# A change to a kernel

A Trainium2 kernel in raw Bass. Each change is traced through the code before it is run; then its result is given, and at the end why.

## The inputs

From the reference program:

~~~python
D_MODEL = 1024
BATCH = 1
SEQ = 512
DEPTH = 2
CHUNK = 128
A_HEADS = 4
A_HEAD_DIM = D_MODEL // 8
A_WIDTH = A_HEADS * A_HEAD_DIM
POOL_WINDOWS = (2, 4, 8, 16)
POOL_GROUPS = len(POOL_WINDOWS)
POOL_DIM = D_MODEL // 8
B_WIDTH = POOL_GROUPS * POOL_DIM
MIX_WIDTH = A_WIDTH + B_WIDTH
IN_WIDTH = 2 * A_WIDTH + B_WIDTH
CONV_DIM = D_MODEL
CONV_WIDTH = 31
FFN_DIM = ((8 * D_MODEL // 3 + 127) // 128) * 128
FFN_CONV_WIDTH = 3
DEEPNORM_ALPHA = (2 * DEPTH) ** 0.25
DEEPNORM_BETA = (8 * DEPTH) ** -0.25
ADA_INIT = 0.5
LN_EPS = 1e-5
N_EVEN = (DEPTH + 1) // 2
N_ODD = DEPTH // 2
_first_inputs = first_inputs
_narrow_inputs = first_inputs
GRID_W = 64
CTX_LEN = 256
HEAD_DIM = 64
MIX_WIDTH_2 = D_MODEL
A_HEADS_2 = MIX_WIDTH_2 // (2 * HEAD_DIM)
A_WIDTH_2 = A_HEADS_2 * HEAD_DIM
DECAY_LORA = 64
ICLR_LORA = 64
GATE_LORA = 128
B_HEADS = MIX_WIDTH_2 // (2 * HEAD_DIM)
B_KV_HEADS = 2
WINDOW = 128
BLOCK = 128
C_HEADS = MIX_WIDTH_2 // (2 * HEAD_DIM)
NA_KH = 8
def setup_inputs(seed=0):
    out = dict(first_inputs(seed))
    for name, value in second_inputs(seed + 1).items():
        if name != "x":
            out[name + "_2"] = value
    return out
def setup_inputs(seed=0):
    import zlib
    import numpy as np
    out = dict(_drawn_inputs(seed))
    spreads = {}
    factors = {'g_post_mix_2': 2.832,
     'g_post_ff_2': 2.887,
     'a_w2_2': 8.0,
     'a_a0_2': 5.018,
     'a_gn_w_2': 4.969,
     'a_gn_b_2': 8.0,
     'b_sink_2': 8.0,
     'c_rpb_2': 5.148,
     'd_q_gain_2': 8.0,
     'd_k_gain_2': 8.0}
    for name, (base, spread) in spreads.items():
        noise = np.random.default_rng([zlib.crc32(name.encode()), seed]).standard_normal(out[name].shape)
        drawn = base * np.exp(spread * noise) if base else spread * noise
        out[name] = __import__('jax').numpy.asarray(drawn.astype(out[name].dtype))
    for name, factor in factors.items():
        out[name] = (out[name] * factor).astype(out[name].dtype)
    return out
~~~

## The kernel

This version passes the check below. Parts that the changes do not touch are left out, as marked.

~~~python
from contextlib import contextmanager
import numpy as np
import concourse.bass as bass
from concourse import mybir
ALU = mybir.AluOpType
ACT = mybir.ActivationFunctionType
AX_X = mybir.AxisListType.X
F32 = mybir.dt.float32
F32R = mybir.dt.float32r
U8 = mybir.dt.uint8
P = 128
D = 1024
DK = D // P
SEQ, CTX = 512, 256
TOK = CTX + SEQ
LAT = slice(CTX, TOK)
CTX_T, LAT_T = CTX // P, SEQ // P
TOK_T = CTX_T + LAT_T
BANK = 512
# ... lines 20 to 24 left out
GN_EPS = 64e-5
# ... lines 26 to 31 left out
HD = 64
GRID_W = 64
NEG_INF = -1e30
ATTN_SCALE = HD ** -0.5
CH = 64
NCH = TOK // CH
CTX_CH = CTX // CH
CW = CH + 1
DECAY = float(np.exp(-0.5))
LEVELS = 6
# ... lines 42 to 44 left out
PIECES = 2
SIDE_BANK = 7
NROT = 7
# ... lines 48 to 85 left out
class WeightStream:
    def __init__(self, nc, drams, vectors):
# ... lines 88 to 92 left out
        self.hi_buf = nc.alloc_sbuf_tensor("weight_hi", [P, PIECES, PIECE], F32R)
        self.lo_buf = nc.alloc_sbuf_tensor("weight_lo", [P, PIECES, PIECE], F32R)
# ... lines 95 to 145 left out
        self.first_piece, self.slot, self.before = {}, [], []
# ... lines 147 to 160 left out
    def load(self, sp, name=None):
# ... lines 162 to 173 left out
        _, n, width = self.blocks[i]
        block = self.ring[:, i % RING, 0:n].rearrange("p (k n) -> p k n", n=width)
        raw = block[:, :, at:at + P] if kind == "columns" else block[:, at:at + 2, :]
        width = P if kind == "columns" else width
        n = raw.shape[1] * width
        at = self.slot[p]
        flat = [x[:, 0:n] for x in self.third_buf] if at == PIECES else [x[:, at, 0:n] for x in (self.hi_buf, self.lo_buf)]
# ... lines 181 to 269 left out
        self.engine, self.sem, self.n = engine, sem, 0
# ... lines 271 to 274 left out
def build(nc, dram, out_dram, debug=None):
    psum = nc.alloc_psum_tensor("banks", [P, NBANK * BANK], F32)
    ps = [psum[:, i * BANK:(i + 1) * BANK] for i in range(NBANK)]
# ... lines 278 to 283 left out
    def sb(name, shape, dt=F32):
        return nc.alloc_sbuf_tensor(unique(name), shape, dt)
    def sem(name):
        return nc.alloc_semaphore(unique(name))
# ... lines 288 to 294 left out
        if debug is None or name not in debug:
# ... lines 296 to 305 left out
    head_ones = sb("head_ones", [P, P])
# ... lines 307 to 313 left out
    resid = sb("residual", [P, TOK_T, D])
# ... lines 315 to 361 left out
        for b, (_, _, _, width) in enumerate(dict(MAIN)[host]):
# ... lines 363 to 476 left out
            loaded, made, silu_done = sem("loaded"), sem("memset"), sem("silu_done")
# ... lines 478 to 611 left out
            loaded, mm_done, evac = sem("loaded"), sem("mm_done"), sem("evacuated")
            chained, var_ready, root_ready = sem("vector_step"), sem("var_ready"), sem("root_ready")
            inv_ready, centred = sem("inv_ready"), sem("centred")
# ... lines 615 to 707 left out
            var_ready, root_ready, inv_ready, centred = sem("var_ready"), sem("root_ready"), sem("inv_ready"), sem("centred")
# ... lines 709 to 856 left out
                    loaded, centre, chained = sem("loaded"), sem("centre_tap"), sem("vector_step")
# ... lines 858 to 917 left out
            mixT = sb("mixT", [P, DK, SEQ])
# ... lines 919 to 936 left out
                loaded, v_done, evac = sem("loaded"), sem("v_done"), sem("evacuated")
                chained, var_ready, root_ready, zeroed = sem("vector_step"), sem("var_ready"), sem("root_ready"), sem("zeroed")
# ... lines 939 to 1095 left out
    def conformer_mixer(hT, affine, out_stage):
        HALF = CONV_W // 2
        MEAN_BANK = 0
        with stage():
# ... lines 1100 to 1108 left out
                loaded, zeroed, mm_done, evac = sem("loaded"), sem("zeroed"), sem("mm_done"), sem("evacuated")
# ... lines 1110 to 1204 left out
            with stage():
# ... lines 1206 to 1208 left out
                loaded, centred, squared = sem("loaded"), sem("centred"), sem("squared")
                chained, var_ready, root_ready, normed, applied = sem("vector_step"), sem("var_ready"), sem("root_ready"), sem("normed"), sem("silu_done")
# ... lines 1211 to 1253 left out
    CTXS, HALVES = slice(0, CTX), (slice(0, BANK), slice(BANK, TOK))
    SHIFT, SCALE, GATE, FF_SHIFT, FF_SCALE, FF_GATE = (i * DK for i in range(6))
    parked = nc.dram_tensor("parked_residual", (P, TOK_T * D), F32, kind="Internal").ap()
# ... lines 1257 to 1279 left out
            self.squared, self.inverted = sem("squared"), sem("inverted")
# ... lines 1281 to 1365 left out
    def flat_of(x):
        return x[:].rearrange("p a b -> p (a b)")
    def out_product_rms_stage(name, left, tiles, gates, bring_back=None, store=False):
        T = len(tiles)
        pieces = sum(nk // 2 for _, nk, _, _ in dict(MAIN)[name])
        with stage():
# ... lines 1372 to 1379 left out
            mm_done, copied, squared = sem("mm_done"), sem("copied"), sem("squared")
            root_ready, chained, gated, added = sem("root_ready"), sem("vector_step"), sem("times_gate"), sem("added")
            brought = sem("residual_back")
            spilled, gate_landed = sem("gate_spilled"), sem("gate_row_landed")
            first = weights.at["pe"]
            with nc.Block() as block:
# ... lines 1386 to 1403 left out
                def _(act):
                    for p in range(pieces // 2 + 1):
                        weights.hi(act, left.share(p))
                    for i in range(T):
                        act.wait_ge(mm_done, i + 1)
                        to = product[:, i, 0:BANK]
# ... lines 1410 to 1532 left out
    def qkv_stage(qk_name, v_name, hT, raw, n_q, vtok, q_segs, q_scale=1.0, then=None, features_of=None, beside=None):
# ... lines 1534 to 1540 left out
        with stage():
# ... lines 1542 to 1544 left out
            N = n_q + n_k
            n_copies = sum(len(segs_of(j)) for j in range(N))
            with nc.Block() as block:
# ... lines 1548 to 1569 left out
                def _(act):
# ... lines 1571 to 1575 left out
                    for j in range(N + (0 if wide else 1)):
# ... lines 1577 to 1580 left out
                        for s in segs_of(j):
# ... lines 1582 to 1586 left out
                            else:
                                to = raw[:, j, s] if j < N else v_feat[:, s]
# ... lines 1589 to 1613 left out
    def norm_rope_stage(raw, n_q, q_cols):
# ... lines 1615 to 1626 left out
        LAT_BANK = {n_q: 5, n_q + 1: 6, 0: 1, 1: 2, 2: 3, 3: 4}
        CTX_BANK = {n_q: 7, n_q + 1: 0}
# ... lines 1629 to 1631 left out
        with stage():
# ... lines 1633 to 1637 left out
            loaded, squared, summed, mean_ready, root_ready = sem("loaded"), sem("squared"), sem("summed"), sem("mean_ready"), sem("root_ready")
            inv_ready, spread, normed, rotated = sem("inv_ready"), sem("inverse_spread"), sem("normed"), sem("rotated")
            with_cos, chained, added = sem("times_cos"), sem("vector_step"), sem("added")
            with nc.Block() as block:
# ... lines 1642 to 1658 left out
                def _(pe):
# ... lines 1660 to 1667 left out
                    def spread_inverse(j):
                        for t in tiles_of(j):
                            at = column[(j, t)]
                            to = ps[CTX_BANK[j]][:, t * P:(t + 1) * P] if t < CTX_T else ps[LAT_BANK[j]][:, (t - CTX_T) * P:(t - CTX_T + 1) * P]
# ... lines 1672 to 1690 left out
                def _(dve):
# ... lines 1692 to 1698 left out
                    def norm(j):
                        col = gain[:, 0:1] if j < n_q else gain[:, 1:2]
# ... lines 1701 to 1730 left out
    def rope_stage(raw):
        n = raw.shape[1]
        with stage():
            turn, cos, sin = sb("turn", [P, P]), sb("cos", [P, SEQ]), sb("sin", [P, SEQ])
            part = sb("turned_part", [P, 2, SEQ])
            loaded, mm_done, turned, chained, added = sem("loaded"), sem("mm_done"), sem("turned"), sem("vector_step"), sem("added")
# ... lines 1737 to 1761 left out
    def attention_stage(raw, k_tile, v_of, vtok, mixT, mix_at, jobs, mix_base=0, sink=None, mask=None, bias=None, park=False, mix_free=None):
# ... lines 1763 to 1775 left out
        with stage():
# ... lines 1777 to 1791 left out
            parked_done, chained = sem("residual_parked"), sem("vector_step")
# ... lines 1793 to 1972 left out
    def windowed_attention(raw, vtok, mixT, mix_free):
        jobs = [(t, None, None) for t in range(CTX_T)]
# ... lines 1975 to 1978 left out
    def odd_mixer():
        jobs = [(CTX_T + n, LAT, None) for n in range(LAT_T)]
        mixT = sb("mixT", [P, DK, SEQ])
# ... lines 1982 to 1998 left out
    R_MU, R_W0, R_A0, R_KK, R_KA, R_RK, R_GW, R_GB = 0, 30, 38, 46, 50, 54, 58, 62
    R_COLS = 66
    def shifted_products_stage(hosts, hT, dests, mu_tiles, rcols, raw, lora, parked_from, park, stored_tile, tables, rotate):
# ... lines 2002 to 2004 left out
        with stage():
            keep = sb("mu_keep", [P, 15])
            copied, chained, shifted = sem("copied"), sem("vector_step"), sem("shifted")
# ... lines 2008 to 2012 left out
            with nc.Block() as block:
                @block.sync
                def _(sp):
                    for dst, table in zip(tables, ("rope_turn", "rope_cos", "rope_sin")):
                        sp.dma_start(dst, dram[table]).then_inc(tables_loaded, 16)
# ... lines 2018 to 2043 left out
                def _(act):
                    def park_tile(j):
                        act.wait_ge(shifted, j + 1)
                        at = (j - parked_from) * TOK
                        act.dma_start(park[:, at:at + TOK], dests[j]).then_inc(stored_tile, 16)
                    weights.hi(act)
                    for j in range(J):
# ... lines 2051 to 2055 left out
                        for s, seg in enumerate((CTXS, LAT)):
                            nc.scalar.copy(raw[:, j % 2, seg], ps[use_of(j, s) % NROT][:, 0:seg.stop - seg.start]).then_inc(copied, 1)
# ... lines 2058 to 2098 left out
    parked_rkv = nc.dram_tensor("parked_rkv", (P, 6 * TOK), F32, kind="Internal").ap()
    def even_mixer(mixT):
        flat2 = flat_of(gate_rows)
        with stage():
            rcols = sb("recurrence_columns", [P, R_COLS])
            lora = sb("lora", [P, 3, TOK])
            r, k, v = (sb(n, [P, 2, TOK]) for n in ("r", "k", "v"))
            with stage():
                raw_b, v_b = sb("qk_b", [P, 6, TOK]), sb("v_b", [P, TOK_T, P])
                rkv_parked = sem("second_half_parked")
                with stage():
                    hT = hT_pair(TOK)
                    loaded = sem("loaded")
                    def load_columns(sp):
                        sp.dma_start(rcols[:], dram["r_cols"]).then_inc(loaded, 16)
                    def columns_loaded(sp):
                        sp.wait_ge(loaded, 16)
                    buffers = (flat2[:, 0:D], flat_of(mixT).rearrange("p (t d) -> p t d", d=D),
                               flat_of(raw_b)[:, 0:4 * BANK].rearrange("p (b n) -> p b n", n=BANK))
                    qkv_stage("b_qk", "b_v", hT, raw_b, 4, v_b, [CTXS, LAT], q_scale=ATTN_SCALE, then="lora", beside=(load_columns, columns_loaded),
                              features_of=lambda: RowFeatures(0, SHIFT, SCALE, all_tiles, hT, "b_qk", 0, buffers))
                    raw = flat2[:, 0:2 * TOK].rearrange("p (b n) -> p b n", b=2)
                    tables = [mixT[:, 6, SEQ:SEQ + P], mixT[:, 6, 0:SEQ], mixT[:, 7, 0:SEQ]]
                    part = mixT[:, 4:6, 0:SEQ]
                    later = mixT[:, 0:6, :]
                    tiles_of = lambda half: [4 * x + 2 * half + j for x in range(3) for j in range(2)]
                    shifted_products_stage(
                        ("lora", "rkv0", "rkv1"), hT,
                        [lora[:, j, :] for j in range(3)] + [x[:, j, :] for x in (r, k, v) for j in range(2)] + [later[:, j, :] for j in range(6)],
                        [12, 13, 14] + tiles_of(0) + tiles_of(1), rcols, raw, [lora[:, j, :] for j in range(3)], 9, parked_rkv, rkv_parked,
                        tables, (raw_b, (*tables, part)))
                windowed_attention(raw_b, v_b, mixT, (rkv_parked, 16 * 6))
            dump("battn", mixT[:, 4:8, :])
            recurrence(rcols, lora, r, k, v, mixT)
    def recurrence(rcols, lora, r, k, v, mixT):
        flat, flat2 = flat_of(resid), flat_of(gate_rows)
        with stage():
            kk = sb("kk", [P, 2, TOK])
            iclr, kdir = sb("iclr_then_b", [P, 4, TOK]), sb("k_dir", [P, 4, TOK])
            run = sb("running_decay", [P, 4, NCH * CW])
            gam = sb("chunk_decay", [P, 2, 4, NCH])
            y = sb("y", [P, 2, TOK])
# ... lines 2141 to 2151 stand in the diff
        return last
    def spread_to_features(banks, by_token):
        for t in all_tiles:
            to = banks[t // 4][:, (t % 4) * P:(t % 4 + 1) * P]
# ... lines 2156 to 2183 stand in the diff
                    sp.dma_start(w2[:], dram["w2"][half]).then_inc(loaded, 16)
                    sp.dma_start(a2[:], dram["a2"][half]).then_inc(loaded, 16)
                    sp.dma_start(reset[:], dram["reset"].partition_broadcast(P)).then_inc(loaded, 16)
                    if masks is not None:
                        before, by_feature, unit, _ = masks
                        sp.dma_start(level_f32, dram["level_masks"]).then_inc(masks_loaded, 16)
                        sp.dma_start(before[:], dram["mask_before"]).then_inc(masks_loaded, 16)
# ... lines 2191 to 2237 stand in the diff
                        d, f = divmod(i, 2)
# ... lines 2239 to 2253 stand in the diff
                                             scale=col(R_KA, f0 + f)).then_inc(kdir_begun, 1)
                    act.wait_ge(tots, 1)
                    nc.scalar.activation(gam[:, 0, :, :], gam[:, 1, :, :], ACT.Exp, scale=-DECAY).then_inc(gam_made, 1)
# ... lines 2257 to 2310 stand in the diff
            squares = [(f, h) for f in range(2) for h in range(2)]
            def area(base, at, n=2):
                return base[:, at * 256:(at + n) * 256]
            def by_pair(x):
                return x.rearrange("p (j m n) -> p j m n", j=4, m=2)
            def by_head(x):
                return x.rearrange("p (h d n) -> p h d n", h=2, d=2)
            def by_slot(x):
                return x.rearrange("p (s n) -> p s n", n=CH)
            def slot(h, j):
                return 4 * h + j
            ar_flat = [area(flat, 2 * i) for i in range(3)]
            AR_IN = [by_pair(x) for x in ar_flat]
            bk_flat = [area(flat, 6 + 2 * i) for i in range(2)]
            BK = [by_pair(x) for x in bk_flat]
            bkt_flat = [area(flat, 10 + 2 * i) for i in range(3)]
            BKT = [by_slot(x) for x in bkt_flat]
            UV = [by_slot(area(flat, 16 + 2 * i)) for i in range(3)]
            AK = [by_slot(area(flat, 22)), by_slot(sb("masked_ak", [P, 2 * 256])[:])]
            G = [by_head(area(flat2, i, 1)) for i in range(3)]
            g_flat = [area(flat2, i, 1).rearrange("p (h n) -> p h n", h=2) for i in range(3)]
# ... lines 2332 to 2334 left out
            RR = sb("masked_r_products", [P, 3, 8, CH])
            xt = sb("x_t", [P, 2, 2 * 256])
            XT = [xt[:, i, :].rearrange("p (r m s n) -> p r m s n", r=2, m=2, s=2) for i in range(2)]
            v_now = sb("v_of_chunk", [P, 2, 2, CH])
            e = sb("decay_factors", [P, 2, 3, 4, CH])
            before, mask_H, unit, level = masks
# ... lines 2341 to 2351 left out
            def chunk(d, c):
                return c if d == 0 else (CTX_CH - 1 - c if c < CTX_CH else NCH + CTX_CH - 1 - c)
# ... lines 2354 to 2371 left out
            with nc.Block() as block:
                @block.sync
                def _(sp):
                    if k_next is not None:
                        sp.dma_start(flat_of(k_next), parked_rkv[:, 2 * TOK:4 * TOK]).then_inc(k_loaded, 16)
                        sp.wait_ge(k_loaded, 16)
                @block.gpsimd
                def _(pool):
                    def decay_bk(c):
                        if c >= 2:
                            pool.wait_ge(bkt_made, c - 1)
                        for src, places in ((bb, slice(1, 3)), (kdir, slice(0, 4, 3))):
                            for d in range(2):
                                js = slice(2 * d, 2 * d + 2)
                                to = bk_flat[c % 2][:, d * 4 * CH:(d + 1) * 4 * CH].rearrange("p (a n) -> p a n", a=4)[:, places, :]
                                pool.wait_ge(e_made, 6 * c + 3 * d + 3)
                                nc.gpsimd.tensor_tensor(to, src[:, js, tokens(d, c)], e[:, c % 2, 2, js, :], ALU.mult).then_inc(bk_decayed, 1)
# ... lines 2389 to 2403 left out
                def _(act):
                    R = run[:].rearrange("p i (c w) -> p i c w", w=CW)
                    def factors(c, d):
# ... lines 2407 to 2411 left out
                        for k, (lo, sign) in enumerate((((0, -DECAY), (1, -DECAY), (1, DECAY)), ((1, -DECAY), (0, -DECAY), (0, DECAY)))[d]):
                            nc.scalar.activation(e[:, c % 2, k, js, :], R[:, js, chunk(d, c), lo:lo + CH], ACT.Exp, scale=sign).then_inc(e_made, 1)
                    def start_inverse(c):
                        if c >= 3:
                            act.wait_ge(u_made, c - 2)
                        nc.scalar.copy(G[c % 3].rearrange("p h d n -> p (h d) n"), unit[:].unsqueeze(1).broadcast_to([P, 4, CH])).then_inc(g_init, 1)
                    def copy_xt(c, l):
                        act.wait_ge(xt_made[c % 2], 5 * (c // 2) + l)
                        nc.scalar.copy(xt[:, c % 2, :].rearrange("p (f n) -> p f n", f=2), pair(c, X_AT, 4 * CH)).then_inc(xt_copied[c % 2], 1)
# ... lines 2421 to 2425 left out
                    def copy_v(c):
# ... lines 2427 to 2429 left out
                        for f in range(2):
                            to = UV[c % 3][half[f]].rearrange("p (h d f) n -> p d h f n", h=2, d=2)[:, :, :, f, :]
                            nc.scalar.copy(to, v_out[half[f]].rearrange("p (d h n) -> p d h n", d=2, h=2)).then_inc(v_copied, 1)
                    def copy_u(c):
                        act.wait_ge(u_made, c + 1)
                        for f in range(2):
                            to = in_b_half(UV[c % 3], f).rearrange("p (a f) n -> p a f n", f=2)[:, :, f, :]
# ... lines 2437 to 2561 left out
                def _(pe):
# ... lines 2563 to 2682 left out
                    for q in range(-3, NCH):
# ... lines 2684 to 2709 left out
                            t(now, 5)
                        if has_new:
                            t(new, 2)
                            b_k_turned(new)
                            v_turned(new)
                        if has_now:
                            g_x(now, 5)
                        if has_new:
                            g_x(new, 2)
                        if has_now:
                            z_from_chunk(now)
                        if coming < NCH:
                            a(coming)
                        if has_new:
                            x(new, 3)
                            t(new, 3)
                        if coming < NCH:
                            main_products(coming, 0)
                        if has_now:
                            z_from_state(now)
                        if coming < NCH:
# ... lines 2731 to 2737 stand in the diff
        with stage():
            g2 = sb("g2", [P, 2 * P])
            brought = sem("brought_back")
            by_token = sb("inverse_by_token", [P, 2, 2 * TOK_T])
            loaded, mean_mm, centred, squared, var_sums, var_ready, root_ready, gate_mm, chained, inv_ready, spread = (sem(n) for n in (
                "loaded", "mean_product", "centred", "squared", "var_sums", "var_ready", "root_ready", "gate_product", "vector_step",
                "inverse_ready", "inverse_spread"))
            with nc.Block() as block:
# ... lines 2746 to 2758 stand in the diff
                        nc.tensor.matmul(ps[i][:, 0:s.stop - s.start], head_ones[:], y[:, f, s], start=True, stop=True).then_inc(mean_mm, 1)
                    for f in range(2):
                        pe.wait_ge(squared, 2 * f + 2)
                        sums_by_token(ps[6 + f], inv[:, f, :]).then_inc(var_sums, 1)
                    def gate_products(f0):
                        for i in (2 * f0, 2 * f0 + 1):
                            f, s = jobs[i]
                            nc.tensor.matmul(ps[i][:, 0:s.stop - s.start], g2[:, f * P:(f + 1) * P], lora[:, 2, s], start=True, stop=True).then_inc(gate_mm, 1)
                    pe.wait_ge(loaded, 16)
                    gate_products(0)
                    for f in range(2):
                        pe.wait_ge(inv_ready, f + 1)
                        if f == 1:
                            pe.wait_ge(var_ready, 2)
                        spread_to_features(ps[4 + 2 * f:6 + 2 * f], by_token[:, f, :]).then_inc(spread, 1)
                    gate_products(1)
                @block.scalar
                def _(act):
                    for i, (f, s) in enumerate(jobs):
                        act.wait_ge(centred, i + 1)
                        nc.scalar.activation(inv[:, f, s], y[:, f, s], ACT.Square).then_inc(squared, 1)
                    for f in range(2):
                        act.wait_ge(var_ready, f + 1)
                        nc.scalar.activation(by_token[:, f, :], by_token[:, f, :], ACT.Sqrt).then_inc(root_ready, 1)
                @block.vector
                def _(dve):
                    step = Chain(dve, chained)
                    for i, (f, s) in enumerate(jobs):
                        dve.wait_ge(mean_mm, i + 1)
                        nc.vector.scalar_tensor_tensor(out=y[:, f, s], in0=ps[i][:, 0:s.stop - s.start], scalar=-1.0 / HD, in1=y[:, f, s],
                                                       op0=ALU.mult, op1=ALU.add).then_inc(centred, 1)
                    for f in range(2):
                        dve.wait_ge(var_sums, f + 1)
                        nc.vector.tensor_scalar(by_token[:, f, :], ps[6 + f][:, 0:2 * TOK_T], 1.0 / HD, GN_EPS, ALU.mult, ALU.add).then_inc(var_ready, 1)
                    for f in range(2):
                        dve.wait_ge(root_ready, f + 1)
                        nc.vector.reciprocal(by_token[:, f, :], by_token[:, f, :]).then_inc(inv_ready, 1)
                    dve.wait_ge(centred, 4)
                    for i, (f, s) in enumerate(jobs):
# ... lines 2798 to 2800 left out
                        step(nc.vector.scalar_tensor_tensor(out=y[:, f, s], in0=y[:, f, s], scalar=rcols[:, R_GW + f0 + f:R_GW + f0 + f + 1],
                                                            in1=mixT[:, f0 + f, s], op0=ALU.mult, op1=ALU.add))
                        dve.wait_ge(gate_mm, i + 1)
                        nc.vector.scalar_tensor_tensor(out=mixT[:, f0 + f, s], in0=y[:, f, s], scalar=rcols[:, R_GB + f0 + f:R_GB + f0 + f + 1],
                                                       in1=ps[i][:, 0:n], op0=ALU.add, op1=ALU.mult)
    def second_block():
        for layer in range(DEPTH):
            tiles = all_tiles if layer == 0 else lat_tiles
            streams = 2 if layer == 0 else 1
            with stage():
                bring = None
                if layer == 0:
                    mixT = sb("mixT", [P, DK, TOK])
# ... lines 2814 to 2817 left out
                    def bring(pool, first, pieces, brought):
                        nc.gpsimd.dma_start(flat_of(resid)[:, 0:CTX_T * D], parked[:, 0:CTX_T * D]).then_inc(brought, 16)
                else:
                    mixT, left = odd_mixer()
# ... lines 2822 to 2904 left out
def second_constants():
# ... lines 2906 to 2910 left out
    col = (t % GRID_W).astype(np.float32)[:, None] * inv_freq.astype(np.float32)
# ... lines 2912 to 2926 left out
    earlier = (i[None, :] < i[:, None])
    both = np.stack([earlier, earlier.T])
# ... lines 2929 to 2993 left out
def kernel(**inputs):
# ... lines 2995 to 2998 left out
    dram = {name: nc.dram_tensor(name, a.shape, mybir.dt.from_np(a.dtype), kind="ExternalInput").ap() for name, a in arrays.items()}
# ... lines 3000 to 3003 left out
~~~

## The check

Each version is built for the chip and then run in the instruction-level simulator with its race detector on. The run must end, and the outputs must be finite and agree with the reference within bounds. A version can fail by a data race, a semaphore race, a deadlock, NaN or inf, wrong values, a read of memory that it has not written, or a refusal by the build. The simulator fills memory that was never written with NaN and refuses most reads of bytes that still belong to an earlier tile.

## Change 1, to the kernel above

~~~diff
--- before.py
+++ after.py
@@ -2141,11 +2141,12 @@
             masks = (sb("mask_before", [P, 2, CH]), sb("masks_by_feature", [P, 2, 4, CH]), sb("unit_squares", [P, CH]),
                      sb("level_masks", [P, LEVELS, 2, CH], U8))
             for half in range(2):
-                prepare_stage(half, rcols, lora, r, k, v, kk, iclr, kdir, run, gam, mixT, flat, masks if half == 0 else None)
+                prepare_stage(half, rcols, lora, r, k, v, kk, iclr, kdir, run, gam, mixT, flat, masks if half == 0 else None, None if half == 0 else y)
                 if half == 0:
                     dump("kk", kk[:]); dump("kdir", kdir[:]); dump("run", run[:]); dump("bb", iclr[:]); dump("bv", mixT[:, 0:2, :])
                 scan_stage(r, y, v, kk, iclr, kdir, run, gam, flat, flat2, masks, k if half == 0 else None)
-                head_norm_stage(half, rcols, lora, r, y, v, mixT, flat)
+                if half == 1:
+                    head_norm_stage(half, rcols, lora, y, mixT, flat)
     def sums_by_token(to, squares):
         for t in all_tiles:
             last = nc.tensor.matmul(to[:, 2 * t:2 * t + 2], squares[:, t * P:(t + 1) * P], head_ones[:, 0:P:HD], start=True, stop=True)
@@ -2156,28 +2157,36 @@
             for h, part in enumerate((slice(0, HD), slice(HD, P))):
                 last = nc.tensor.matmul(to[part], by_token[:, 2 * t + h:2 * t + h + 1].broadcast_to([P, HD]), ident[:], start=True, stop=True)
         return last
-    def prepare_stage(half, rcols, lora, r, k, v, kk, iclr, kdir, run, gam, mixT, flat, masks):
+    def prepare_stage(half, rcols, lora, r, k, v, kk, iclr, kdir, run, gam, mixT, flat, masks, scanned_y):
         f0 = 2 * half
+        norm = scanned_y is not None
+        y = scanned_y
         col = lambda at, f: rcols[:, at + f:at + f + 1]
         SW = NCH * CW
         sg = flat[:, 0:2 * SW].rearrange("p (b n) -> p b n", b=2)
         tmp = flat[:, 2 * SW:2 * SW + 2 * TOK].rearrange("p (b n) -> p b n", b=2)
         tmp2 = flat[:, 2 * SW + 2 * TOK:2 * SW + 3 * TOK]
+        y_squares = flat[:, 2 * SW + 3 * TOK:2 * SW + 5 * TOK].rearrange("p (b n) -> p b n", b=2)
+        level_f32 = flat[:, 16 * 4 * CH:16 * 4 * CH + LEVELS * 2 * CH]
+        jobs = [(f, s) for f in range(2) for s in range(2)]
+        width = [seg.stop - seg.start for seg in HALVES]
         with stage():
             w2, a2 = sb("w2", [P, 2, 2 * P]), sb("a2", [P, 2, 2 * P])
+            g2 = sb("g2", [P, 2 * P])
             reset = sb("reset", [P, SW])
             omka = sb("one_minus_ka", [P, 4])
             by_token = sb("inverse_by_token", [P, 2, 2 * TOK_T])
+            y_by_token = sb("y_inverse_by_token", [P, 2, 2 * TOK_T])
             loaded, zeroed, w_mm, w_sig, a_mm, a_sig, scanned = (sem(n) for n in (
                 "loaded", "zeroed", "w_product", "w_sigmoid", "a_product", "a_sigmoid", "scanned"))
-            kk_sq, kk_sums, kk_root, r_ready, r_mm, chained, kk_inverse, kk_spread, omka_made, kdir_begun = (sem(n) for n in (
-                "kk_squared", "kk_sums", "kk_root", "bonus_terms", "bonus_product", "vector_step", "kk_inverse", "kk_spread",
+            kk_sq, kk_sums, kk_root, r_ready, r_mm, chained, kk_inverse, kk_spread, kk_normed, omka_made, kdir_begun = (sem(n) for n in (
+                "kk_squared", "kk_sums", "kk_root", "bonus_terms", "bonus_product", "vector_step", "kk_inverse", "kk_spread", "kk_normed",
                 "one_minus_ka_made", "k_dir_begun"))
-            sq_made = sem("kk_unnormed")
-            tots = sem("totals")
-            gam_made = sem("chunk_decays")
+            sq_made, tots, gam_made = sem("kk_unnormed"), sem("totals"), sem("chunk_decays")
             masks_loaded, levels_cast = sem("masks_loaded"), sem("levels_cast")
-            level_f32 = flat[:, 16 * 4 * CH:16 * 4 * CH + LEVELS * 2 * CH]
+            g_loaded, brought, mean_mm, centred, squared, var_sums, var_ready, root_ready, inv_ready, y_spread, fronted, gate_mm, normed = (
+                sem(n) for n in ("g2_loaded", "brought_back", "mean_product", "centred", "squared", "var_sums", "var_ready", "root_ready",
+                                 "inverse_ready", "inverse_spread", "y_scaled", "gate_product", "y_gated"))
             with nc.Block() as block:
                 @block.sync
                 def _(sp):
@@ -2191,47 +2200,96 @@
                         sp.dma_start(by_feature[:], dram["masks_by_feature"][:, 0:2]).then_inc(masks_loaded, 16)
                         sp.dma_start(unit[:], dram["unit_squares"]).then_inc(masks_loaded, 16)
                         sp.wait_ge(masks_loaded, 64)
+                    if norm:
+                        sp.dma_start(g2[:], dram["g2"][half - 1]).then_inc(g_loaded, 16)
+                        sp.dma_start(flat_of(r), parked_rkv[:, 0:2 * TOK]).then_inc(brought, 16)
+                        sp.dma_start(flat_of(v), parked_rkv[:, 4 * TOK:6 * TOK]).then_inc(brought, 16)
+                        sp.wait_ge(brought, 32)
                 @block.gpsimd
                 def _(pool):
                     for b in range(2):
                         nc.gpsimd.memset(sg[:, b, :], 0.0).then_inc(zeroed, 1)
                 @block.tensor
                 def _(pe):
+                    def w_product(i):
+                        d, f = divmod(i, 2)
+                        if i == 0:
+                            pe.wait_ge(kk_normed, 2)
+                        else:
+                            pe.wait_ge(w_sig, 2 * i)
+                        for s, seg in enumerate(HALVES):
+                            nc.tensor.matmul(ps[4 + s][:, 0:width[s]], w2[:, d, f * P:(f + 1) * P], lora[:, 0, seg],
+                                             start=True, stop=True).then_inc(w_mm, 1)
+                    def a_product(i):
+                        d, f = divmod(i, 2)
+                        if i == 0:
+                            pe.wait_ge(kk_normed, 4)
+                        else:
+                            pe.wait_ge(a_sig, 2 * i)
+                        for s, seg in enumerate(HALVES):
+                            nc.tensor.matmul(ps[6 + s][:, 0:width[s]], a2[:, d, f * P:(f + 1) * P], lora[:, 1, seg],
+                                             start=True, stop=True).then_inc(a_mm, 1)
+                    def spread_y(f):
+                        pe.wait_ge(centred, 4)
+                        pe.wait_ge(inv_ready, f + 1)
+                        spread_to_features(ps[2 * f:2 * f + 2], y_by_token[:, f, :]).then_inc(y_spread, 1)
+                    def gates(f):
+                        pe.wait_ge(fronted, 2 * f + 2)
+                        for s, seg in enumerate(HALVES):
+                            nc.tensor.matmul(ps[2 * f + s][:, 0:width[s]], g2[:, f * P:(f + 1) * P], lora[:, 2, seg],
+                                             start=True, stop=True).then_inc(gate_mm, 1)
+                    if norm:
+                        for i, (f, s) in enumerate(jobs):
+                            nc.tensor.matmul(ps[i][:, 0:width[s]], head_ones[:], y[:, f, HALVES[s]], start=True, stop=True).then_inc(mean_mm, 1)
                     for f in range(2):
                         pe.wait_ge(kk_sq, f + 1)
                         sums_by_token(ps[7][:, f * 2 * TOK_T:(f + 1) * 2 * TOK_T], tmp[:, f, :]).then_inc(kk_sums, 1)
+                    if norm:
+                        for f in range(2):
+                            pe.wait_ge(squared, 2 * f + 2)
+                            sums_by_token(ps[6][:, f * 2 * TOK_T:(f + 1) * 2 * TOK_T], y_squares[:, f, :]).then_inc(var_sums, 1)
+                    pe.wait_ge(kk_inverse, 1)
+                    spread_to_features(ps[4:6], by_token[:, 0, :]).then_inc(kk_spread, 1)
+                    if norm:
+                        pe.wait_ge(var_ready, 2)
+                    spread_to_features(ps[6:8], by_token[:, 1, :]).then_inc(kk_spread, 1)
+                    if norm:
+                        spread_y(0)
                     pe.wait_ge(loaded, 48)
-                    for i in range(4):
-                        d, f = divmod(i, 2)
-                        if i >= 2:
-                            pe.wait_ge(w_sig, 2 * (i - 1))
-                        for s, seg in enumerate(HALVES):
-                            nc.tensor.matmul(ps[2 * (i % 2) + s][:, 0:seg.stop - seg.start], w2[:, d, f * P:(f + 1) * P],
-                                             lora[:, 0, seg], start=True, stop=True).then_inc(w_mm, 1)
-                        if i == 1:
-                            pe.wait_ge(kk_root, 1)
-                        if i >= 2:
-                            pe.wait_ge(a_sig, 2 * (i - 1))
-                        for s, seg in enumerate(HALVES):
-                            nc.tensor.matmul(ps[4 + 2 * (i % 2) + s][:, 0:seg.stop - seg.start], a2[:, d, f * P:(f + 1) * P],
-                                             lora[:, 1, seg], start=True, stop=True).then_inc(a_mm, 1)
-                    pe.wait_ge(kk_inverse, 1)
-                    for f in range(2):
-                        pe.wait_ge(w_sig, 6 + 2 * f)
-                        spread_to_features(ps[2 * f:2 * f + 2], by_token[:, f, :]).then_inc(kk_spread, 1)
-                    pe.wait_ge(a_sig, 8)
+                    w_product(0)
+                    a_product(0)
+                    if norm:
+                        spread_y(1)
+                    w_product(1)
+                    a_product(1)
+                    if norm:
+                        pe.wait_ge(g_loaded, 16)
+                        gates(0)
+                        gates(1)
+                    for i in range(2, 4):
+                        w_product(i)
+                        a_product(i)
                     for f in range(2):
                         pe.wait_ge(r_ready, f + 1)
+                        if norm:
+                            pe.wait_ge(normed, 2 * f + 2)
                         for s, seg in enumerate(HALVES):
-                            nc.tensor.matmul(ps[4 + 2 * f + s][:, 0:seg.stop - seg.start], head_ones[:], tmp[:, f, seg],
-                                             start=True, stop=True).then_inc(r_mm, 1)
+                            nc.tensor.matmul(ps[2 * f + s][:, 0:width[s]], head_ones[:], tmp[:, f, seg], start=True, stop=True).then_inc(r_mm, 1)
                 @block.scalar
                 def _(act):
                     for f in range(2):
                         act.wait_ge(sq_made, f + 1)
                         nc.scalar.activation(tmp[:, f, :], kk[:, f, :], ACT.Square).then_inc(kk_sq, 1)
+                    if norm:
+                        for i, (f, s) in enumerate(jobs):
+                            act.wait_ge(centred, i + 1)
+                            nc.scalar.activation(y_squares[:, f, HALVES[s]], y[:, f, HALVES[s]], ACT.Square).then_inc(squared, 1)
                     act.wait_ge(kk_sums, 2)
                     nc.scalar.activation(by_token[:].rearrange("p f n -> p (f n)"), ps[7][:, 0:4 * TOK_T], ACT.Sqrt).then_inc(kk_root, 1)
+                    if norm:
+                        for f in range(2):
+                            act.wait_ge(var_ready, f + 1)
+                            nc.scalar.activation(y_by_token[:, f, :], y_by_token[:, f, :], ACT.Sqrt).then_inc(root_ready, 1)
                     act.wait_ge(zeroed, 2)
                     act.wait_ge(omka_made, 1)
                     for i in range(4):
@@ -2239,15 +2297,15 @@
                         if i >= 2:
                             act.wait_ge(scanned, i - 1)
                         for s, seg in enumerate(HALVES):
-                            n = (seg.stop - seg.start) // CH
+                            n = width[s] // CH
                             c0 = seg.start // CH
                             to = sg[:, i % 2, :].rearrange("p (c w) -> p c w", w=CW)[:, c0:c0 + n, 1:CW]
                             act.wait_ge(w_mm, 2 * i + s + 1)
-                            nc.scalar.activation(to, ps[2 * (i % 2) + s][:, 0:n * CH].rearrange("p (c w) -> p c w", w=CH), ACT.Sigmoid,
+                            nc.scalar.activation(to, ps[4 + s][:, 0:n * CH].rearrange("p (c w) -> p c w", w=CH), ACT.Sigmoid,
                                                  bias=rcols[:, R_W0 + 4 * d + f0 + f:R_W0 + 4 * d + f0 + f + 1]).then_inc(w_sig, 1)
                         for s, seg in enumerate(HALVES):
                             act.wait_ge(a_mm, 2 * i + s + 1)
-                            nc.scalar.activation(iclr[:, i, seg], ps[4 + 2 * (i % 2) + s][:, 0:seg.stop - seg.start], ACT.Sigmoid,
+                            nc.scalar.activation(iclr[:, i, seg], ps[6 + s][:, 0:width[s]], ACT.Sigmoid,
                                                  bias=rcols[:, R_A0 + 4 * d + f0 + f:R_A0 + 4 * d + f0 + f + 1]).then_inc(a_sig, 1)
                         act.wait_ge(a_sig, 2 * i + 2)
                         nc.scalar.activation(kdir[:, i, :], iclr[:, i, :], ACT.Identity, bias=omka[:, f0 + f:f0 + f + 1],
@@ -2257,54 +2315,96 @@
                 @block.vector
                 def _(dve):
                     step = Chain(dve, chained)
+                    chunks = run[:].rearrange("p i (c w) -> p i c w", w=CW)
                     def scan(i):
                         dve.wait_ge(w_sig, 2 * i + 2)
                         nc.vector.tensor_tensor_scan(out=run[:, i, :], data0=reset[:], data1=sg[:, i % 2, :], initial=0.0,
                                                      op0=ALU.mult, op1=ALU.add).then_inc(scanned, 1)
-                    def finish_kdir(i):
+                    def finish_kdir_and_b(i):
                         dve.wait_ge(kdir_begun, i + 1)
                         step(nc.vector.tensor_tensor(kdir[:, i, :], kdir[:, i, :], k[:, i % 2, :], ALU.mult))
+                        nc.vector.tensor_tensor(iclr[:, i, :], iclr[:, i, :], kk[:, i % 2, :], ALU.mult)
+                    def bonus(f):
+                        step(nc.vector.tensor_tensor(tmp2, kdir[:, f, :], kdir[:, 2 + f, :], ALU.add))
+                        if norm:
+                            dve.wait_ge(brought, 32)
+                        nc.vector.scalar_tensor_tensor(out=tmp[:, f, :], in0=tmp2, scalar=col(R_RK, f0 + f), in1=r[:, f, :],
+                                                       op0=ALU.mult, op1=ALU.mult).then_inc(r_ready, 1)
+                        dve.wait_ge(r_ready, f + 1)
+                    def from_the_end(i):
+                        nc.vector.tensor_tensor(chunks[:, i], gam[:, 1, i].unsqueeze(2).broadcast_to([P, NCH, CW]), chunks[:, i], ALU.subtract)
+                    def scale_y(f):
+                        dve.wait_ge(y_spread, f + 1)
+                        for s, seg in enumerate(HALVES):
+                            nc.vector.tensor_tensor(y[:, f, seg], y[:, f, seg], ps[2 * f + s][:, 0:width[s]], ALU.mult).then_inc(fronted, 1)
+                        for s, seg in enumerate(HALVES):
+                            dve.wait_ge(fronted, 2 * f + s + 1)
+                            step(nc.vector.scalar_tensor_tensor(out=y[:, f, seg], in0=y[:, f, seg], scalar=col(R_GW, f0 - 2 + f),
+                                                                in1=mixT[:, f0 - 2 + f, seg], op0=ALU.mult, op1=ALU.add))
+                    def gate_y(f):
+                        for s, seg in enumerate(HALVES):
+                            dve.wait_ge(gate_mm, 2 * f + s + 1)
+                            nc.vector.scalar_tensor_tensor(out=mixT[:, f0 - 2 + f, seg], in0=y[:, f, seg], scalar=col(R_GB, f0 - 2 + f),
+                                                           in1=ps[2 * f + s][:, 0:width[s]], op0=ALU.add, op1=ALU.mult).then_inc(normed, 1)
                     for f in range(2):
                         nc.vector.tensor_scalar(kk[:, f, :], k[:, f, :], col(R_KK, f0 + f), None, ALU.mult).then_inc(sq_made, 1)
                     nc.vector.tensor_scalar(omka[:], rcols[:, R_KA:R_KA + 4], -1.0, 1.0, ALU.mult, ALU.add).then_inc(omka_made, 1)
+                    if norm:
+                        for i, (f, s) in enumerate(jobs):
+                            seg = HALVES[s]
+                            dve.wait_ge(mean_mm, i + 1)
+                            nc.vector.scalar_tensor_tensor(out=y[:, f, seg], in0=ps[i][:, 0:width[s]], scalar=-1.0 / HD, in1=y[:, f, seg],
+                                                           op0=ALU.mult, op1=ALU.add).then_inc(centred, 1)
                     flat_inverse = by_token[:].rearrange("p f n -> p (f n)")
                     dve.wait_ge(kk_root, 1)
                     step(nc.vector.tensor_scalar(flat_inverse, flat_inverse, 1e-12, None, ALU.max))
                     nc.vector.reciprocal(flat_inverse, flat_inverse).then_inc(kk_inverse, 1)
-                    dve.wait_ge(loaded, 48)
-                    scan(0)
-                    if masks is not None:
+                    if norm:
+                        dve.wait_ge(var_sums, 2)
+                        for f in range(2):
+                            nc.vector.tensor_scalar(y_by_token[:, f, :], ps[6][:, f * 2 * TOK_T:(f + 1) * 2 * TOK_T], 1.0 / HD, GN_EPS,
+                                                    ALU.mult, ALU.add).then_inc(var_ready, 1)
+                    else:
                         dve.wait_ge(masks_loaded, 64)
                         nc.vector.tensor_copy(masks[3][:].rearrange("p l d n -> p (l d n)"), level_f32).then_inc(levels_cast, 1)
-                    scan(1)
-                    finish_kdir(0)
-                    scan(2)
-                    finish_kdir(1)
-                    scan(3)
-                    dve.wait_ge(scanned, 4)
-                    chunks = run[:].rearrange("p i (c w) -> p i c w", w=CW)
-                    nc.vector.tensor_copy(gam[:, 1, :, :], chunks[:, :, :, CH]).then_inc(tots, 1)
-                    dve.wait_ge(kk_sq, 2)
-                    for f in range(2):
-                        finish_kdir(2 + f)
-                        step(nc.vector.tensor_tensor(tmp2, kdir[:, f, :], kdir[:, 2 + f, :], ALU.add))
-                        nc.vector.scalar_tensor_tensor(out=tmp[:, f, :], in0=tmp2, scalar=col(R_RK, f0 + f), in1=r[:, f, :],
-                                                       op0=ALU.mult, op1=ALU.mult).then_inc(r_ready, 1)
-                        dve.wait_ge(r_ready, f + 1)
                     for f in range(2):
                         dve.wait_ge(kk_spread, f + 1)
                         for s, seg in enumerate(HALVES):
-                            step(nc.vector.tensor_tensor(kk[:, f, seg], kk[:, f, seg], ps[2 * f + s][:, 0:seg.stop - seg.start], ALU.mult))
+                            nc.vector.tensor_tensor(kk[:, f, seg], kk[:, f, seg], ps[4 + 2 * f + s][:, 0:width[s]], ALU.mult).then_inc(kk_normed, 1)
+                    if norm:
+                        for f in range(2):
+                            dve.wait_ge(root_ready, f + 1)
+                            nc.vector.reciprocal(y_by_token[:, f, :], y_by_token[:, f, :]).then_inc(inv_ready, 1)
+                        dve.wait_ge(centred, 4)
+                    dve.wait_ge(kk_normed, 4)
+                    dve.wait_ge(loaded, 48)
+                    if norm:
+                        scale_y(0)
+                    scan(0)
+                    if norm:
+                        scale_y(1)
+                    scan(1)
+                    finish_kdir_and_b(0)
+                    if norm:
+                        gate_y(0)
+                    scan(2)
+                    finish_kdir_and_b(1)
+                    if norm:
+                        gate_y(1)
+                    scan(3)
+                    dve.wait_ge(scanned, 4)
+                    nc.vector.tensor_copy(gam[:, 1, :, :], chunks[:, :, :, CH]).then_inc(tots, 1)
+                    finish_kdir_and_b(2)
+                    bonus(0)
                     dve.wait_ge(tots, 1)
-                    for i in range(2, 4):
-                        nc.vector.tensor_tensor(chunks[:, i], gam[:, 1, i].unsqueeze(2).broadcast_to([P, NCH, CW]), chunks[:, i], ALU.subtract)
-                    dve.wait_ge(kdir_begun, 4)
-                    for i in range(4):
-                        nc.vector.tensor_tensor(iclr[:, i, :], iclr[:, i, :], kk[:, i % 2, :], ALU.mult)
+                    from_the_end(2)
+                    finish_kdir_and_b(3)
+                    bonus(1)
+                    from_the_end(3)
                     for f in range(2):
                         for s, seg in enumerate(HALVES):
                             dve.wait_ge(r_mm, 2 * f + s + 1)
-                            step(nc.vector.tensor_tensor(mixT[:, f0 + f, seg], ps[4 + 2 * f + s][:, 0:seg.stop - seg.start], v[:, f, seg], ALU.mult))
+                            step(nc.vector.tensor_tensor(mixT[:, f0 + f, seg], ps[2 * f + s][:, 0:width[s]], v[:, f, seg], ALU.mult))
     def scan_stage(r, y, v, kk, bb, kdir, run, gam, flat, flat2, masks, k_next):
         with stage():
             half = (slice(0, HD), slice(HD, P))
@@ -2731,7 +2831,7 @@
                             main_products(coming, 1)
                         if has_new:
                             g_x(new, 3)
-    def head_norm_stage(half, rcols, lora, r, y, v, mixT, flat):
+    def head_norm_stage(half, rcols, lora, y, mixT, flat):
         f0 = 2 * half
         inv = flat[:, 0:2 * TOK].rearrange("p (b n) -> p b n", b=2)
         jobs = [(f, s) for f in range(2) for s in HALVES]
@@ -2746,13 +2846,8 @@
                 @block.sync
                 def _(sp):
                     sp.dma_start(g2[:], dram["g2"][half]).then_inc(loaded, 16)
-                    if half == 0:
-                        sp.dma_start(flat_of(r), parked_rkv[:, 0:2 * TOK]).then_inc(brought, 16)
-                        sp.dma_start(flat_of(v), parked_rkv[:, 4 * TOK:6 * TOK]).then_inc(brought, 16)
-                        sp.wait_ge(brought, 32)
-                    else:
-                        sp.dma_start(flat[:, CTX_T * D:], parked[:, CTX_T * D:]).then_inc(brought, 16)
-                        sp.wait_ge(brought, 16)
+                    sp.dma_start(flat[:, CTX_T * D:], parked[:, CTX_T * D:]).then_inc(brought, 16)
+                    sp.wait_ge(brought, 16)
                 @block.tensor
                 def _(pe):
                     for i, (f, s) in enumerate(jobs):
~~~

### Trace

1. Hunks in order.
   - Caller: `prepare_stage` gains `scanned_y` (None for half 0, `y` for half 1). `head_norm_stage` runs only for half 1 and loses `r`, `v`.
   - Setup: `y_squares` in `flat`, new tiles `g2` and `y_by_token`, 14 more semaphores (`kk_normed` and 13 for the norm).
   - Sync: `g2`, `r` and `v` are loaded here in half 1.
   - PE: mean products on banks 0-3, kk sums on bank 7, y sums on bank 6, kk spread on 4-7, w on 4-5, a on 6-7, y spread, gates and bonus on 0-3.
   - ACT: extra squares and roots, new banks.
   - DVE: reordered, with the half-0 norm interleaved.
   - `head_norm_stage`: the half-0 branch is dropped.

2. Layout in `flat` (6*1024 = 6144 columns). SW = 12*65 = 780. `sg` is 0:1560, `tmp` 1560:3096, `tmp2` 3096:3864, `y_squares` 3864:5400, `level_f32` 4096:4864. Do the last two collide? `level_f32` is loaded only with masks (half 0), and `y_squares` is written only under `norm` (half 1). They never coexist, and 5400 is inside 6144.

3. Space. `g2` is 256*4 = 1024 B and `y_by_token` 24*4 = 96 B. The prepare tiles are then about 2048+2048+1024+3120+16+96+96 = 8448 B. The scan stage at the same nesting shows `RR` 6144, `xt` 4096, `v_now` 1024, `e` 6144 and `masked_ak` 2048, about 19 KiB. The peak is not in the prepare stage. The Trainium skill's overview page gives 256 semaphores per core; about 37 are named here. Lines 278 to 294, around the `sem` helper, are partly left out, so an exact live total cannot be formed.

4. Who writes `y`, `r`, `v` before half 1 reads them? `y` comes from scan 0, whose Block has ended. `k` was loaded in scan 0 and awaited by `sp.wait_ge(k_loaded, 16)`. `r` and `v` are overwritten only after scan 0. `bonus` has `dve.wait_ge(brought, 32)`, which needs both DMAs complete, before reading `r`; the only `v` read is later on DVE. `sp` also waits for 32. `g2` is guarded by `pe.wait_ge(g_loaded, 16)`.

5. Banks 4-7 at the start of half 1. kk sums use bank 7 columns 0:24, y sums bank 6 columns 0:24. ACT reads bank 7 after `kk_sums` 2, and DVE reads bank 6 after `var_sums` 2. The spread to banks 4-5 waits for `kk_inverse` 1. The spread to 6-7 adds `pe.wait_ge(var_ready, 2)`, so bank 6 has been read. Bank 7 was read before `kk_root`, which precedes `kk_inverse`. DVE reads of 4-5 while PE writes 6-7 are in different banks, which the PSUM page allows.

6. Can the w or a products overwrite a spread still being read? `w_product(0)` waits for `kk_normed` 2, both reads of 4 and 5; `a_product(0)` for 4, the reads of 6 and 7. `w_product(1)` waits for `w_sig` 2, middle trip i=2 for 4, last i=3 for 6: each means every earlier sigmoid has finished. The a path uses the same counts on `a_sig`. ACT reads bank `4 + s` after `w_mm` 2i+s+1, matching. Closed.

7. Banks 0-3 in half 1. Job i writes bank i = 2f+s; DVE centres after `mean_mm` i+1. `spread_y(f)` waits for `centred` 4 and `inv_ready` f+1, so the banks are free. `gates(0)` waits for `fronted` 2 and `gates(1)` for 4; these are on the instructions that read the spread. `gate_y` waits for `gate_mm` 2f+s+1 and increments `normed`. The bonus product waits for `normed` 2f+2 before reusing banks 2f and 2f+1. In half 0 these banks have no prior user in the Block.

8. Is there a cycle? DVE issues `centred` 4 and then waits for `kk_root`. ACT does kk squares, y squares after `centred`, then `kk_sums` 2: PE supplies that after `kk_sq`, before y sums. So `kk_root` arrives. DVE then gives `kk_inverse`, waits for `var_sums` 2 (PE needs `squared` 4, already issued by ACT) and gives `var_ready`, on which both PE and ACT wait. PE gives both `kk_spread`, DVE gives `kk_normed` 4, then `inv_ready` 2 after ACT's roots. PE's `spread_y(0)` passes.

9. The later part. DVE `scale_y(0)`, then `scan(0)` needs `w_sig` 2, from `w_product(0)`, which PE issues before `spread_y(1)`. `scale_y(1)` needs `y_spread` 2, then PE does products 1 and gates. `gates(1)` needs `fronted` 4, which `scale_y(1)` gives. `scan(1)` needs `w_sig` 4, issued before the gates. ACT i=2 waits for `scanned` 1 and i=3 for 2; DVE `scan(2)` follows `gate_y(0)`, whose `gate_mm` 2 needs only earlier work. `scan(3)` needs `w_sig` 8, whose product waits for `w_sig` 6 and `a_sig` entries that ACT reaches after `scanned` 2. The bonus needs `kdir_begun` 3 and 4. Nothing closes a loop.

10. Half 0 order: DVE gives `kk_inverse`, waits for `masks_loaded` 64 (four DMAs), casts, then waits for `kk_spread`. PE needs only `kk_inverse`. All `norm` waits are skipped. No cycle.

11. In-place hazards on DVE. The skill's VectorE page says the DRAIN does not make a same-engine read-after-write safe.
   - kk: written with `kk_normed`, and `dve.wait_ge(kk_normed, 4)` precedes its use in b.
   - y: `scale_y` rewrites after `centred` 4; the next op waits for `fronted` 2f+s+1; its result goes through `step`. Lines 271 to 274 are left out, but the kept pair of a stepped max and an unstepped reciprocal on the same tile depends on `step` waiting.
   - `tmp2`: `bonus(0)` waits for `r_ready` 1 before `bonus(1)` overwrites it.
   - `run`: `from_the_end` follows `tots` 1, after the copy that reads it; `gam` is complete by the same wait.

12. Moved b multiply: `iclr[:, i, :]` is overwritten while ACT might still read it for `kdir`? `dve.wait_ge(kdir_begun, i + 1)` is on that very read. Each i has its own `iclr` row, so later sigmoids do not touch it. `kk[:, i % 2, :]` is normalised by then. Bonus f needs kdir f and 2+f: `bonus(0)` follows finishes 0 and 2, `bonus(1)` follows 1 and 3.

13. `tmp` overwritten by the bonus while PE still reads squares? PE's kk sums precede `kk_spread`, on which DVE waited; PE matmuls complete in order. ACT's y squares read y before `root_ready`, which precedes `inv_ready`, `y_spread` and the rewrite of y.

14. Values. Half 1 normalises rows `f0 - 2 + f` = 0, 1 with `dram["g2"][0]`, GW columns 58 and 59 and GB 62 and 63: mean, square, scale, GW plus bonus row, then GB and gate, as the old stage did. New bonus rows are 2 and 3, disjoint. Scan 1 overwrites y only after the Block. Each VectorE op has at most one PSUM tensor input; GpSimd gets only SBUF.

15. `head_norm_stage(1)` keeps the `parked` load into columns from 2048, above `inv` (0:1536). Lines 2798 to 2800 are left out; they lie between the waits and the y product.

16. Weighing: no fault is met. The riskiest new access is the gate product into banks 0-3 while the spread is being consumed, closed by `pe.wait_ge(fronted, 2 * f + 2)`, with the bonus reuse closed by `pe.wait_ge(normed, 2 * f + 2)`. The forecast is that the version passes; the residual doubt is in the unseen helpers.

Verdict before the run: it passes the check (chance of passing: 88 in 100).

### Result

The version passed the check. It also gave the right result on a Trainium2 chip.

## Why change 1 passed

A near version failed with a data race:

~~~text
PsumBankConflict: PSUM bank conflict (core 0): DVE READ(banks) and the earlier PE WRITE(banks) both use PSUM bank 6, partitions 0-31, and nothing orders them: the earlier instruction is PE instruction #8169 and engine DVE is only synchronized with PE instructions through #8163.
Prior Instruction I-18125 :  PE Matmult out=[dt.float32@banks_set+3094:[[4096, 128], [1, 2]]] in=[dt.float32@head_ones.1_set:[[128, 128], [64, 2]], dt.float32@residual.1_set+5272:[[6144, 128], [1, 128]]] start_tensor_calc=True stop_tensor_calc=True tile_size=(128, 128) tile_position=(0, 0)  update:S[var_sums.2]++1
[cut]
~~~

From that version to this one:

~~~diff
--- before.py
+++ after.py
@@ -2361,6 +2361,6 @@
                     nc.vector.reciprocal(flat_inverse, flat_inverse).then_inc(kk_inverse, 1)
                     if norm:
+                        dve.wait_ge(var_sums, 2)
                         for f in range(2):
-                            dve.wait_ge(var_sums, f + 1)
                             nc.vector.tensor_scalar(y_by_token[:, f, :], ps[6][:, f * 2 * TOK_T:(f + 1) * 2 * TOK_T], 1.0 / HD, GN_EPS,
                                                     ALU.mult, ALU.add).then_inc(var_ready, 1)
~~~

The place where the near version broke is PSUM bank 6 in half 1. The variance sums of both `f` go there: `sums_by_token(ps[6][:, f * 2 * TOK_T:(f + 1) * 2 * TOK_T], y_squares[:, f, :])` writes columns 0:24, 12 for each `f`, and DVE reads the same bank to form `y_by_token`. The columns for `f` = 0 and `f` = 1 are disjoint, but the bank is one.

The line that keeps it right is `dve.wait_ge(var_sums, 2)` before the loop: DVE reads nothing until both groups of matmuls have completed.

The near version had `dve.wait_ge(var_sums, f + 1)` inside the loop. Its first read then needed only `var_sums` 1, while PE could still be writing the second group. The message fits exactly: a DVE read and a PE write in bank 6, the write being a matmul that increments `var_sums.2` and whose output spans two columns; DVE was synchronized only through PE instruction #8163, and the write was #8169.

The deciding rule is on the PSUM page and in the message: two engines must not access one bank × quadrant at once, even at disjoint columns. The removed `head_norm_stage` path for half 0 could wait with `f + 1` because its sums went to `ps[6 + f]`, a bank each.

The trace in hindsight. The forecast was right. Step 5 decided it: DVE reads bank 6 only after `var_sums` 2. It stated the wait without saying that a per-`f` wait would collide, and step 16 ranked the gate product as riskiest instead. Step 9 is false in one place: "`scan(3)` needs `w_sig` 8, whose product waits for `w_sig` 6 and `a_sig` entries"; `w_product(3)` waits for `w_sig` 6 alone, though `a_product(2)` ahead of it on PE waits for `a_sig` 4. Nor does ACT reach these after `scanned` 2: `w_sig` 6 comes after `scanned` 1, and `a_sig` 4 before any wait on `scanned`. Steps 3 and 11 leaned on left-out lines, for the semaphore and space totals and for `Chain`. The pass settles both for the build and simulator, and the chip gave the right result.

To carry over. When results that had a PSUM bank each are packed into one bank × quadrant, check that the reader waits for the last write there, or that each later write there waits for the read; a wait for the write of its own columns alone is not enough.
